# A change to a kernel

A Trainium2 kernel in Tile. Each change is traced through the code before it is run; then its result is given, and at the end why.

## The inputs

From the reference program:

~~~python
D_MODEL = 1024
BATCH = 1
SEQ = 1024
DEPTH = 1
D_PLE = 256
M_HEADS = 4
M_HEAD_DIM = 128
M_WIDTH = M_HEADS * M_HEAD_DIM
M_CONV = 5
M_CHUNK = 64
N_GATE = 4 * M_HEADS
A_HEADS = 8
A_KV_HEADS = 2
A_HEAD_DIM = 64
A_WIDTH = A_HEADS * A_HEAD_DIM
A_KV_WIDTH = A_KV_HEADS * A_HEAD_DIM
A_GROUP = A_HEADS // A_KV_HEADS
WINDOW = 128
A_BLOCK = 128
MIX_WIDTH = M_WIDTH + A_WIDTH
IN_WIDTH = 4 * M_WIDTH + N_GATE + A_WIDTH + 2 * A_KV_WIDTH
D_FF = ((-(-8 * D_MODEL // 3) + 255) // 256) * 256
ALPHA = (2 * DEPTH) ** 0.25
BETA = (8 * DEPTH) ** -0.25
LN_EPS = 1e-5
MH_EPS = 1e-6
kernel_name = "hybrid_mlstm_swa_deepnorm_encoder"
_first_inputs = setup_inputs
_narrow_inputs = setup_inputs
~~~

The reference program's inputs, by name, type and shape:

~~~text
x: float32 [1, 1024, 1024]
p: float32 [1, 1, 1024, 256]
w_in: float32 [1, 1024, 2832]
b_gate: float32 [1, 16]
conv_w: float32 [1, 5, 1024]
conv_b: float32 [1, 1024]
mlstm_norm_g: float32 [1, 512]
attn_sink: float32 [1, 8]
w_out: float32 [1, 1024, 1024]
ln1_g: float32 [1, 1024]
ln1_b: float32 [1, 1024]
w_ffn_in: float32 [1, 1024, 5632]
w_ffn_out: float32 [1, 2816, 1024]
ln2_g: float32 [1, 1024]
ln2_b: float32 [1, 1024]
w_ple_gate: float32 [1, 1024, 1024]
w_ple_proj: float32 [1, 256, 1024]
~~~

## The kernel

This version passes the check below. Parts that the changes do not touch are left out, as marked.

~~~python
from contextlib import ExitStack
import concourse.bass as bass
import concourse.tile as tile
from concourse import mybir
from concourse._compat import with_exitstack
F32 = mybir.dt.float32
F32R = mybir.dt.float32r
AF = mybir.ActivationFunctionType
ALU = mybir.AluOpType
AX = mybir.AxisListType
PSUM = bass.MemoryType.PSUM
DRAM = bass.MemoryType.DRAM
P = 128
D = 1024
S = 1024
KT = D // P
NT = S // P
MH = 4
AH = 8
FT = 22
ALPHA = 2.0 ** 0.25
LN_EPS = 1e-5
MH_EPS = 1e-6
BIG = 1e30
C0W = 272
RA = (1, 3, 1)
RM = 2.0
NPL = 2
@with_exitstack
def hybrid_layer(
    ctx: ExitStack,
    tc: tile.TileContext,
    xT, xn, pT, wc0, wqk, waq, wv, wo, wout, wffi, wffo, wpg, wpp,
    cols, bgate, sinkr, ln1g, ln1b, ln2g, ln2b, identd, nrd, maskd,
    out,
):
    nc = tc.nc
    pe, act, dve, pool = nc.tensor, nc.scalar, nc.vector, nc.gpsimd
    const = ctx.enter_context(tc.tile_pool(name="const", bufs=1))
    xp = ctx.enter_context(tc.tile_pool(name="xp", bufs=1))
    yp = ctx.enter_context(tc.tile_pool(name="yp", bufs=1))
    wp = ctx.enter_context(tc.tile_pool(name="wp", bufs=1))
    pj = ctx.enter_context(tc.tile_pool(name="pj", bufs=3, space=PSUM))
    dr = ctx.enter_context(tc.tile_pool(name="dr", bufs=1, space=DRAM))
    NX = 16
# ... lines 46 to 49 left out
    def section_sb(name):
        scope_s.close()
        cur["wk"] = scope_s.enter_context(tc.tile_pool(name="wk" + name, bufs=1, reuse_waits="tile"))
    def section_ps(name, psum):
        scope_p.close()
        cur["ps"] = scope_p.enter_context(tc.tile_pool(name="ps" + name, bufs=1, space=PSUM, reuse_waits="tile"))
        cur["psn"] = psum
    def section(name, psum):
        section_sb(name)
        section_ps(name, psum)
    def W(shape, dt, name, bufs=1, tag=None):
        return cur["wk"].tile(shape, dt, name=name, tag=tag or name, bufs=bufs)
    def X(shape, dt, name):
        return xp.tile(shape, dt, name=name, tag="X", bufs=NX)
    def Y(shape, dt, name):
        return yp.tile(shape, dt, name=name, tag="Y", bufs=8)
    def bank(name, tag):
        return cur["ps"].tile([P, 512], F32, name=name, tag=tag, bufs=cur["psn"][tag])
    def pjb(name):
        return pj.tile([P, 512], F32, name=name, tag="pj")
    def flat(t):
        return t.rearrange("p a b -> p (a b)")
    def split(dst_hi, dst_lo, src, eng_lo=None):
        act.copy(dst_hi, src)
        if eng_lo == "halves":
            for c in range(2):
                cs = slice(c * 512, c * 512 + 512)
                pool.tensor_tensor(dst_lo[:, cs], src[:, cs], dst_hi[:, cs].bitcast(F32), ALU.subtract)
            return
        (eng_lo or pool).tensor_tensor(dst_lo, src, dst_hi.bitcast(F32), ALU.subtract)
    def load_w(src, shape, name, eng_lo=None, raw=None):
        if raw is None:
            raw = wp.tile([P] + shape, F32, name="raw_" + name, tag="raw", bufs=2)
        nc.sync.dma_start(raw, src)
        hi = wp.tile([P] + shape, F32R, name="hi_" + name, tag="whi", bufs=4)
        lo = wp.tile([P] + shape, F32R, name="lo_" + name, tag="wlo", bufs=4)
        f = flat if len(shape) == 2 else (lambda t: t)
        split(f(hi), f(lo), f(raw), eng_lo)
        return hi, lo
    last = {}
    def mm3(o, ah, al, bh, bl, start, stop, goes_on=False):
        pe.matmul(o, ah, bh, start=start, stop=False, skip_group_check=goes_on)
        pe.matmul(o, ah, bl, start=False, stop=False, skip_group_check=goes_on)
        last["mm"] = pe.matmul(o, al, bh, start=False, stop=stop, skip_group_check=goes_on)
    fillers, running, done = [], [], set()
    def until(name):
        while name not in done:
            fill(1)
    def fill(n):
# ... lines 99 to 114 left out
    def fillr():
        owed[0] += RM
        fill(int(owed[0]))
        owed[0] -= int(owed[0])
    def drain(n=0):
        while len(fillers) + len(running) > n:
            fill(1)
    def filler(load, body):
        st = {}
        def once():
            if "w" not in st:
                st["w"] = load()
        return {"load": once, "body": lambda: body(st["w"])}
    def proj_T(src, name, evac):
        def body(w):
            wh, wl = w
            for hf in range(2):
                o = pjb("pj_" + name)
                for kt in range(KT):
                    kp, j = divmod(kt, 2)
                    mm3(o, wh[:, kt, :], wl[:, kt, :], xh[kp, hf][:, j, :], xl[kp, hf][:, j, :], kt == 0, kt == KT - 1)
                    yield 1
                evac(o, hf)
            done.add(name)
        return filler(lambda: load_w(src, [8, P], name), body)
    section("S", {"c": 5})
    one_c = const.tile([P, 1], F32, name="one_c")
# ... lines 142 to 144 left out
    c0_cuts = [(0, 2), (2, 5), (5, 8)]
    def load_x(kp, hf, eng_lo, halves=False):
        raw = W([P, 2, 512], F32, f"xraw{kp}{hf}", 11, "xraw")
        h = X([P, 2, 512], F32R, f"xh{kp}{hf}")
# ... lines 149 to 154 left out
        def half(j):
            nc.sync.dma_start(raw[:, j, :], xT[kp, hf][:, j, :])
            split(h[:, j, :], l[:, j, :], raw[:, j, :], eng_lo)
        return half
    def load_c0(i):
        a, b = c0_cuts[i]
        raw = W([P, b - a, C0W], F32, f"c0raw{i}", 11, "xraw")
# ... lines 162 to 164 left out
        hi = wp.tile([P, b - a, C0W], F32R, name="hi_c00", tag="whi", bufs=4)
        lo = wp.tile([P, b - a, C0W], F32R, name="lo_c00", tag="wlo", bufs=4)
        c0.append((hi, lo))
        def part(j):
            nc.sync.dma_start(raw[:, j, :], wc0[:, j, :])
            split(hi[:, j, :], lo[:, j, :], raw[:, j, :], dve)
        return part
    def c0_at(kt):
        for i, (a, b) in enumerate(c0_cuts):
            if a <= kt < b:
                return c0[i][0][:, kt - a, :], c0[i][1][:, kt - a, :]
    def xs(kt, t):
        hf, tt = divmod(t, 4)
        kp, j = divmod(kt, 2)
        s = slice(tt * P, (tt + 1) * P)
        return xh[kp, hf][:, j, s], xl[kp, hf][:, j, s]
    first = [load_c0(0)] + [load_x(0, hf, dve, True) for hf in range(2)]
    for j in range(2):
        for piece in first:
# ... lines 184 to 192 left out
    ident = const.tile([P, P], F32, name="ident")
    nc.sync.dma_start(ident, identd)
    bg = const.tile([P, 16], F32, name="bg")
    nc.sync.dma_start(bg, bgate.to_broadcast([P, 16]))
    colt = const.tile([P, 8, 8], F32, name="colt")
    nc.sync.dma_start(colt, cols)
    snk = const.tile([P, 4, 2], F32, name="snk")
    nc.sync.dma_start(snk.rearrange("p a b -> p (a b)"), sinkr.to_broadcast([P, 8]))
    mhalf = const.tile([P, 4], F32, name="mhalf")
    dve.memset(mhalf, -0.5)
    nsnk = const.tile([P, 4, 2], F32, name="nsnk")
# ... lines 204 to 206 left out
        def evac(o, hf):
            if hf == 0:
                q2[j] = [Y([P, S], F32R, f"q2_{j}_{i}") for i in range(2)]
                biasd[j] = W([P, 2, 384], F32, "bias", 1)
                for i in range(2):
                    dve.tensor_scalar(biasd[j][:, i, :], nr, float(2.0 ** -(j + 4 * i + 1)), None, ALU.mult)
            cs = slice(hf * 512, hf * 512 + 512)
            for i in range(2):
                src = o[i * 64:i * 64 + 64, :]
                act.activation(q2[j][i][0:64, cs], src, AF.Copy, scale=0.125)
                dve.scalar_tensor_tensor(q2[j][i][64:128, cs], src, 0.125, q2[j][i][0:64, cs].bitcast(F32), ALU.mult, ALU.subtract)
        return proj_T(waq[j], f"aq{j}", evac)
    qk = {}
    def qk_tile(ct):
        def evac(o, hf):
            if hf == 0:
                pre = qk["pre", ct] = prep.tile([P, S + 4], F32, name="pre", tag="pre")
# ... lines 224 to 238 left out
    for kt in range(KT):
# ... lines 240 to 246 left out
    prep = scope_c.enter_context(tc.tile_pool(name="prep", bufs=1, reuse_waits="tile"))
# ... lines 248 to 252 left out
    GI = W([P, 2, MH, NT], F32, "GI")
    GF = W([P, 2, MH, NT], F32, "GF")
# ... lines 255 to 265 left out
    for hf in range(2):
# ... lines 267 to 327 left out
    mc = gB[:G64, 280:284]
# ... lines 329 to 335 left out
    mwd = dr.tile([2, MH, NT, 2, P], F32, name="mwd")
# ... lines 337 to 347 left out
    gcol = const.tile([P, 4, 64], F32, name="gcol")
# ... lines 349 to 352 left out
    mixa = dr.tile([2, 2, 2, P, S], F32, name="mixa")
    vd = dr.tile([NT, P, 512], F32, name="vd")
    vu = []
    for kp in range(4):
        raw = wp.tile([P, 2, 512], F32, name=f"vraw{kp}", tag="raw", bufs=2)
# ... lines 358 to 360 left out
    def v_tile(t):
        def body(w):
            o = pjb("pn_v")
            for kt in range(KT):
                ah, al = xs(kt, t)
                kp, j = divmod(kt, 2)
                mm3(o, ah, al, vu[kp][0][:, j, :], vu[kp][1][:, j, :], kt == 0, kt == KT - 1)
                yield 1
            vo = W([P, 512], F32, "vo", 1)
            act.copy(vo, o)
            nc.sync.dma_start(vd[t], vo)
        return filler(lambda: None, body)
    ed, etd, opd = {}, {}, {}
    def span(n):
        k0, k1 = max(0, n - 1), min(NT, n + 2)
        return k0, k1, (k1 - k0) * P
    def scores(j, n):
        until(f"aq{j}")
        k0, k1, L = span(n)
# ... lines 380 to 400 left out
        k0, k1, L = span(n)
# ... lines 402 to 413 left out
        k0, k1, L = span(n)
# ... lines 415 to 447 left out
    def o_tile(h):
        def evac(o, hf):
            if hf == 0:
                sod[h] = Y([P, S], F32, f"so{h}")
            act.activation(sod[h][:, hf * 512:hf * 512 + 512], o, AF.Sigmoid)
        return proj_T(wo[h], f"o{h}", evac)
    hsd = {}
    def mlstm_head(h):
# ... lines 456 to 463 left out
        for hf in range(2):
# ... lines 465 to 497 left out
        for hf in range(2):
# ... lines 499 to 520 left out
            for cc in range(4):
# ... lines 522 to 524 left out
                for d in range(2):
                    no_c = c == (0, 7)[d]
                    o = nd[:, d * 129:d * 129 + 129]
                    pe.matmul(o, pw[d][:, cc, :], va, start=True, stop=no_c)
                    if not no_c:
                        pe.matmul(o, qw[d][:, cc, :], Cs[d][:, c, :], start=False, stop=True)
                ndv = nd[:, 0:258].rearrange("p (d e) -> p d e", e=129)
                den = W([P, 2, 2], F32, "den", 4)
                dve.tensor_copy(den[:, 0, :], ndv[:, :, 128])
                dve.scalar_tensor_tensor(den[:, 1, :], den[:, 0, :], -1.0, den[:, 0, :], ALU.mult, ALU.max)
                dve.tensor_tensor(den[:, 1, :], den[:, 1, :], cFL.rearrange("p (d x) -> p d x", d=2)[:, :, h * 8 + c], ALU.max)
                dve.reciprocal(den[:, 1, :], den[:, 1, :])
                act.activation(hs[:, cc, :], ndv[:, 0, 0:128], AF.Copy, scale=den[:, 1, 0:1])
                dve.scalar_tensor_tensor(hs[:, cc, :], ndv[:, 1, 0:128], den[:, 1, 1:2], hs[:, cc, :], ALU.mult, ALU.add)
                dve.bn_stats(bs[:, cc, :], hs[:, cc, :])
                dve.bn_aggr(mv[:, cc, :], bs[:, cc, :])
                fillr()
            rs = W([P, 4], F32, "rs", 2)
            dve.tensor_scalar(rs, mv[:, :, 1], MH_EPS, None, ALU.add)
            pool.tensor_tensor(rs, rs, mhalf, ALU.pow)
            for cc in range(4):
                dve.tensor_scalar(hs[:, cc, :], hs[:, cc, :], mv[:, cc, 0:1], rs[:, cc:cc + 1], ALU.subtract, ALU.mult)
            hsd[h, hf] = hs
    def gated(h):
        until(f"o{h}")
        so = sod[h]
        for hf in range(2):
            hs = hsd[h, hf]
            tr = bank("tr", "ma")
            for cc in range(4):
                pe.transpose(tr[:, cc * P:(cc + 1) * P], hs[:, cc, :], ident)
            ss = so[:, hf * 512:hf * 512 + 512]
            dve.scalar_tensor_tensor(ss, tr, colt[:, h, 6:7], ss, ALU.mult, ALU.mult)
            fillr()
    def finish(h, hf):
        hp, hj = divmod(h, 2)
        if hj == 0:
            mh[hp, hf] = X([P, 2, 512], F32R, f"mh{hp}{hf}")
            ml[hp, hf] = X([P, 2, 512], F32R, f"ml{hp}{hf}")
        split(mh[hp, hf][:, hj, :], ml[hp, hf][:, hj, :], sod[h][:, hf * 512:hf * 512 + 512], dve)
    ya = [None] * NT
    stat, x1h, x1l = {}, {}, {}
    def out_proj(t, nh, kps, u, first):
        hf, tt = divmod(t, 4)
        s = slice(tt * P, (tt + 1) * P)
        o = pjb("yo")
        for kp in kps:
            for j in range(2):
                mm3(o, mh[kp, hf][:, j, s], ml[kp, hf][:, j, s], u[nh, kp][0][:, j, :], u[nh, kp][1][:, j, :],
                    kp == kps[0] and j == 0, kp == kps[1] and j == 1)
                yield 1
        ys = ya[t][:, nh * 512:nh * 512 + 512]
        if first:
            dve.scalar_tensor_tensor(ys, ys, ALPHA, o, ALU.mult, ALU.add)
        else:
            dve.tensor_tensor(ys, ys, o, ALU.add)
            if nh == 0:
                stat[t] = W([P, 2, 6], F32, "st1", 8)
            dve.bn_stats(stat[t][:, nh, :], ys)
    def load_wout(kps, eng):
        return {(nh, kp): load_w(wout[nh, kp], [2, 512], f"wo{nh}{kp}", eng) for nh in range(2) for kp in kps}
    def out_att(u):
        for jp in range(2):
            for hf in range(2):
                mh[2 + jp, hf] = X([P, 2, 512], F32R, f"mh{2 + jp}{hf}")
                ml[2 + jp, hf] = X([P, 2, 512], F32R, f"ml{2 + jp}{hf}")
                for q, dst in enumerate((mh, ml)):
                    nc.sync.dma_start(dst[2 + jp, hf].bitcast(F32), mixa[q, jp, :, :, hf * 512:hf * 512 + 512].rearrange("j p s -> p j s"))
        for nh in range(2):
            for t in range(NT):
                if nh == 0:
                    ya[t] = Y([P, D], F32, f"y{t}")
                    nc.sync.dma_start(ya[t], xn[t])
                yield from out_proj(t, nh, (2, 3), u, True)
    fillers += [qk_tile(2), qk_tile(3), qk_tile(4), qk_tile(5), o_tile(0), qk_tile(6), qk_tile(7), o_tile(1), o_tile(2), o_tile(3),
                filler(lambda: load_wout((2, 3), pool), out_att)]
    for h in range(MH):
        mlstm_head(h)
# ... lines 603 to 605 left out
        for hf in range(2):
            finish(h, hf)
    gated(MH - 1)
    for hf in range(2):
        finish(MH - 1, hf)
    drain()
    scope_s.close()
    scope_c.close()
    section("F", {"xt": 2, "fo": 3})
    def F4(shape, dt, name):
        return W(shape, dt, name, 16, "F4")
    g1a = F4([P, D], F32, "g1a")
    nc.sync.dma_start(g1a, ln1g.to_broadcast([P, D]))
    b1a = F4([P, D], F32, "b1a")
    nc.sync.dma_start(b1a, ln1b.to_broadcast([P, D]))
    def ln1_norm(t):
        y = ya[t]
        mv = W([P, 2], F32, "mv1", 3)
        rs = W([P, 2], F32, "rs1", 3)
        dve.bn_aggr(mv, stat[t])
        dve.tensor_scalar(rs[:, 0:1], mv[:, 1:2], LN_EPS, None, ALU.add)
        pool.tensor_tensor(rs[:, 0:1], rs[:, 0:1], mhalf[:, 0:1], ALU.pow)
        dve.scalar_tensor_tensor(rs[:, 1:2], mv[:, 0:1], -1.0, rs[:, 0:1], ALU.mult, ALU.mult)
        for nh in range(2):
            ys = y[:, nh * 512:nh * 512 + 512]
            act.activation(ys, ys, AF.Identity, scale=rs[:, 0:1], bias=rs[:, 1:2])
            dve.tensor_tensor(ys, ys, g1a[:, nh * 512:nh * 512 + 512], ALU.mult)
            pool.tensor_tensor(ys, ys, b1a[:, nh * 512:nh * 512 + 512], ALU.add)
        nc.sync.dma_start(yd[t], y)
    def ln1_tr(t):
        hf, tt = divmod(t, 4)
        s = slice(tt * P, (tt + 1) * P)
        y = ya[t]
        if tt == 0:
            for kp in range(4):
                x1h[kp, hf] = (F4 if hf == 0 else X)([P, 2, 512], F32R, f"x1h{kp}{hf}")
                x1l[kp, hf] = (F4 if hf == 0 else X)([P, 2, 512], F32R, f"x1l{kp}{hf}")
        for q in range(2):
            tb = bank("x1t", "xt")
            for kk in range(4):
                kt = q * 4 + kk
                pe.transpose(tb[:, kk * P:(kk + 1) * P], y[:, kt * P:(kt + 1) * P], ident)
            for kk2 in range(2):
                kp = q * 2 + kk2
                tv = tb[:, kk2 * 256:kk2 * 256 + 256].rearrange("p (a b) -> p a b", b=P)
                act.copy(x1h[kp, hf][:, :, s], tv)
                dve.tensor_tensor(x1l[kp, hf][:, :, s], tv, x1h[kp, hf][:, :, s].bitcast(F32), ALU.subtract)
    yd = dr.tile([NT, P, D], F32, name="yd")
    u = load_wout((0, 1), dve)
    for t in range(4):
        list(out_proj(t, 0, (0, 1), u, False))
    for t in range(NT):
        list(out_proj(t, 1, (0, 1), u, False))
        if t < 4:
            list(out_proj(t + 4, 0, (0, 1), u, False))
        ln1_norm(t)
        if t >= 1:
            ln1_tr(t - 1)
    NPR = FT // 2
    HB = {1: 0, 2: 1, 7: 2, 6: 3, 5: 4, 4: 5, 3: 6}
    SB = {7: 0, 3: 1, 5: 2, 6: 3}
    hb = [dr.tile([7, P, 2, 512], F32, name=f"hb{q}") for q in range((NPR + 1) // 2)]
    sb = [dr.tile([4, P, 2, 512], F32, name=f"sb{q}") for q in range((NPR + 1) // 2)]
    hy = {}
    def hidden(i):
        r, k = divmod(i, 2)
        if k == 0:
            hy[r] = Y([P, 2, 512], F32, f"ya{r}"), Y([P, 2, 512], F32, f"yb{r}")
        return hy[r][0][:, k, :], hy[r][1][:, 1 - k, :]
    def to_dram(dst, m0, r, src):
        n = src.shape[1]
        nc.sync.dma_start(dst[r // 2][m0:m0 + n, :, r % 2, :].rearrange("m p c -> p m c"), src)
    def hidden_sums(r):
        ta, tb = hy[r]
        b00, b10, b11, b01 = ta[:, 0, :], ta[:, 1, :], tb[:, 0, :], tb[:, 1, :]
        tc_, td = Y([P, 2, 512], F32, f"yc{r}"), Y([P, 2, 512], F32, f"yd{r}")
        for dst, x, y_ in ((tc_[:, 0, :], b01, b11), (tc_[:, 1, :], b00, tc_[:, 0, :]),
                           (td[:, 0, :], b01, b00), (td[:, 1, :], b10, tc_[:, 1, :])):
            dve.tensor_tensor(dst, x, y_, ALU.subtract)
        to_dram(hb, 0, r, ta)
        to_dram(hb, 2, r, tc_)
        to_dram(hb, 4, r, td)
        to_dram(hb, 6, r, tb[:, 0:1, :])
    def weight_sums(r):
        a0, a1 = X([P, 2, 512], F32, f"sa{r}"), X([P, 2, 512], F32, f"sb{r}")
        nc.sync.dma_start(a0, wffo[r, 0])
        nc.sync.dma_start(a1, wffo[r, 1])
        x00, x01, x10, x11 = a0[:, 0, :], a0[:, 1, :], a1[:, 0, :], a1[:, 1, :]
        dve.tensor_tensor(x00, x10, x00, ALU.subtract)
        dve.tensor_tensor(x10, x10, x11, ALU.add)
        dve.tensor_tensor(x11, x00, x11, ALU.add)
        dve.tensor_tensor(x01, x01, x11, ALU.subtract)
        to_dram(sb, 0, r, a0)
        to_dram(sb, 2, r, a1)
    def blk(k, hf):
        return [(x1h[2 * k + q, hf], x1l[2 * k + q, hf]) for q in range(2)]
    def f32(t):
        return t.bitcast(F32)
    def ffn_plain(i, w, hf):
        b = []
        for q in range(2):
            o = pjb("fi")
            for kt in range(KT):
                kp, j = divmod(kt, 2)
                mm3(o, w[q][0][:, kt, :], w[q][1][:, kt, :], x1h[kp, hf][:, j, :], x1l[kp, hf][:, j, :], kt == 0, kt == KT - 1)
            b.append(o)
        g = hd[i][hf]
        act.activation(g, b[0], AF.Silu)
        dve.tensor_tensor(g, g, b[1], ALU.mult)
    def plain_w(i):
        return [load_w(wffi[i, q], [8, P], f"fi{i}{q}", "halves") for q in range(2)]
    def staging(shape, name, tag="raw", bufs=2):
        return wp.tile(shape, F32, name=name, tag=tag, bufs=bufs)
    def diff(new, plus, minus, name, engs, stage):
        r = []
        for q in range(2):
            h, l = new([P, 2, 512], F32R, f"{name}h{q}"), new([P, 2, 512], F32R, f"{name}l{q}")
            t = flat(stage([P, 2, 512], f"{name}s{q}"))
            eng = engs[q]
            eng.tensor_tensor(t, flat(f32(plus[q][0])), flat(f32(minus[q][0])), ALU.subtract)
            eng.tensor_tensor(t, t, flat(f32(plus[q][1])), ALU.add)
            eng.tensor_tensor(t, t, flat(f32(minus[q][1])), ALU.subtract)
            act.copy(flat(h), t)
            dve.tensor_tensor(flat(l), t, flat(f32(h)), ALU.subtract)
            r.append((h, l))
        return r
    def wino_w(i):
        rg = wp.tile([P, 8, P], F32, name=f"rg{i}", tag="raw", bufs=2)
        nc.sync.dma_start(rg, wffi[i, 0])
        ru = wp.tile([P, 8, P], F32, name=f"ru{i}", tag="raw", bufs=2)
        nc.sync.dma_start(ru, wffi[i, 1])
        def pair(k):
            return (wp.tile([P, 8, P], F32R, name=f"a{k}h{i}", tag="whi", bufs=4),
                    wp.tile([P, 8, P], F32R, name=f"a{k}l{i}", tag="wlo", bufs=4))
        lo, up = slice(0, 4), slice(4, 8)
        def tmp(name):
            return W([P, 4, P], F32, f"{name}{i}", 2, "tmp")
        def halves(pr, sl, src):
            split(pr[0][:, sl, :], pr[1][:, sl, :], src, dve)
        p1 = pair(1)
        split(flat(p1[0]), flat(p1[1]), flat(rg), dve)
        s3, s2 = tmp("s3"), tmp("s2")
        (dve if i == NPL else pool).tensor_tensor(s3, ru[:, lo, :], rg[:, lo, :], ALU.subtract)
        (dve if i == NPL else pool).tensor_tensor(s2, s3, ru[:, up, :], ALU.add)
        p4, p2, p3 = pair(4), pair(2), pair(3)
        halves(p4, lo, s3)
        s4 = tmp("s4")
        pool.tensor_tensor(s4, rg[:, up, :], s2, ALU.subtract)
        halves(p2, lo, s2)
        halves(p2, up, s4)
        s1 = tmp("s1")
        pool.tensor_tensor(s1, ru[:, lo, :], ru[:, up, :], ALU.add)
        halves(p3, up, s1)
        halves(p3, lo, ru[:, up, :])
        return (p1, 0), (p1, 4), (p2, 4), (p3, 0), (p3, 4), (p2, 0), (p4, 0)
    us = {}
    def ffn_wino(i, w):
        r, k = divmod(i, 2)
        ha, hb_ = hidden(i)
        if k == 0:
            us[r] = X([P, 2, 512], F32, f"us{r}")
        u = us[r][:, k, :]
        def prod(m, o, first):
            (pr, k0), bb = w[m - 1], bs[m - 1]
            for kt in range(4):
                q, j = divmod(kt, 2)
                mm3(o, pr[0][:, k0 + kt, :], pr[1][:, k0 + kt, :], bb[q][0][:, j, :], bb[q][1][:, j, :],
                    first and kt == 0, kt == 3, not first)
        oa, ob, oc = bank("ma", "w"), pjb("mb"), bank("mc", "w")
        od = pjb("md") if i == NPL else None
        prod(1, oa, True)
        act.copy(ha, oa)
        prod(2, ob, True)
        add(ha, ha, ob)
        act.activation(ha, ha, AF.Silu)
        if od is not None:
            prod(3, od, True)
            prod(5, oc, True)
            act.copy(u, oc)
        prod(6, oa, False)
        act.copy(hb_, oa)
        if od is None:
            prod(5, oc, True)
            act.copy(u, oc)
        prod(7, oa, False)
        add(u, u, oa)
        if od is None:
            prod(3, oc, False)
            add(hb_, hb_, oc)
        else:
            add(hb_, hb_, od)
            add(hb_, hb_, oc)
        act.activation(hb_, hb_, AF.Silu)
        dve.tensor_tensor(hb_, hb_, u, ALU.mult)
        prod(4, oa, False)
        dve.tensor_tensor(ha, ha, oa, ALU.mult)
    def add(dst, x, y_, eng=None):
        (eng or dve).tensor_tensor(dst, x, y_, ALU.add)
    w = [plain_w(i) for i in range(NPL)]
    ln1_tr(7)
    hd = [hidden(i) for i in range(NPL)]
    ffn_plain(0, w[0], 0)
    t1 = diff(X, blk(0, 1), blk(0, 0), "t1", (dve, dve), staging)
    t3 = diff(F4, blk(0, 1), blk(1, 1), "t3", (pool, pool), lambda sh, n: F4(sh, F32, n))
    t2 = diff(X, blk(1, 1), t1, "t2", (dve, dve), lambda sh, n: F4(sh, F32, n))
    t4 = diff(F4, blk(1, 0), t2, "t4", (dve, pool), lambda sh, n: X(sh, F32, n))
    ffn_plain(0, w[0], 1)
    for i in range(1, NPL):
        for hf in (1, 0):
            ffn_plain(i, w[i], hf)
    section_ps("G", {"w": 5})
    b11, b21, b22 = blk(0, 0), blk(1, 0), blk(1, 1)
    bs = [b11, b21, b22, t4, t1, t2, t3]
    hidden_sums(0)
    summed = 0
    for i in range(NPL, FT):
        ffn_wino(i, wino_w(i))
        if i % 2:
            hidden_sums(i // 2)
        while summed < min(NPR, (i - NPL + 1) * 2 // 3):
            weight_sums(summed)
            summed += 1
    ya = []
    for t in range(NT):
        ya.append(Y([P, D], F32, f"x1{t}"))
        nc.sync.dma_start(ya[t], yd[t])
    MORDER = (1, 2, 7, 6, 5, 3, 4)
    AOF = {1: (0, 0), 2: (0, 1), 7: (1, 0), 6: (1, 0), 5: (0, 0), 3: (0, 1), 4: (1, 1)}
    BOF = {1: (0, 0), 2: (1, 0), 7: (0, 1), 6: (0, 1), 5: (0, 0), 3: (1, 1), 4: (1, 0)}
    ASUM = {7: ((1, 0), (1, 0), (0, 0), ALU.subtract), 6: ((1, 0), (1, 0), (1, 1), ALU.add),
            5: ((0, 0), (0, 0), (1, 0), ALU.add), 3: ((0, 1), (0, 1), (1, 0), ALU.subtract)}
    BSUM = {7: ((0, 1), (0, 1), (1, 1), ALU.subtract), 6: ((0, 1), (0, 0), (0, 1), ALU.subtract),
            5: ((0, 0), (1, 1), (0, 1), ALU.subtract), 4: ((1, 0), (1, 0), (0, 1), ALU.subtract)}
    def block_sum(raws, what, u, eng):
        if what is not None:
            (dst, x, y_, op), (r, nj) = what, u
            eng.tensor_tensor(raws[dst][r][:, :nj, :], raws[x][r][:, :nj, :], raws[y_][r][:, :nj, :], op)
    def piece(new, raw, nj, name, eng):
        h, l = new(name)
        act.copy(h[:, :nj, :], raw[:, :nj, :])
        eng.tensor_tensor(l[:, :nj, :], raw[:, :nj, :], f32(h[:, :nj, :]), ALU.subtract)
        return h, l
    def wpair(name):
        return [wp.tile([P, 2, 512], F32R, name=f"{name}{c}", tag=f"w{c}", bufs=4) for c in ("hi", "lo")]
    def fpair(name):
        return [F4([P, 2, 512], F32R, f"{name}{c}") for c in ("hi", "lo")]
    def run(o, units, tts=range(4)):
        for ui, (a, b, nj) in enumerate(units):
            for j in range(nj):
                for tt in tts:
                    s = slice(tt * P, (tt + 1) * P)
                    mm3(o[tt], b[0][:, j, s], b[1][:, j, s], a[0][:, j, :], a[1][:, j, :],
                        ui == 0 and j == 0, ui == len(units) - 1 and j == nj - 1)
    def temps(new, name):
        ts = [new([P, 2, 512], F32, f"{name}{i}") for i in range(2)]
        return [ts[tt // 2][:, tt % 2, :] for tt in range(4)]
    def yv(nh, hf, tt):
        return ya[hf * 4 + tt][:, nh * 512:nh * 512 + 512]
    def load_h(new, src, name, eng):
        a, b = new(name)
        for j in range(2):
            raw = W([P, 512], F32, f"r_{name}{j}", 2, "tmp")
            nc.sync.dma_start(raw, src[:, j, :])
            split(a[:, j, :], b[:, j, :], raw, eng)
        return a, b
    def load_raw(new, src, name):
        t = new([P, 2, 512], F32, name)
        nc.sync.dma_start(t, src)
        return t
    def embed(g, nh, hf, tt):
        act.activation(g, g, AF.Sigmoid)
        o = pjb("plp")
        s = slice(tt * P, (tt + 1) * P)
        for j in range(2):
            mm3(o, pu[hf][0][:, j, s], pu[hf][1][:, j, s], wu[nh][0][:, j, :], wu[nh][1][:, j, :], j == 0, j == 1)
        dve.tensor_tensor(g, g, o, ALU.mult)
        ys = yv(nh, hf, tt)
        dve.scalar_tensor_tensor(ys, ys, ALPHA, g, ALU.mult, ALU.add)
    def tmpg(name):
        return W([P, 512], F32, name, 2, "tmp")
    rawg = {}
    for (nh, k), new in (((0, 0), X), ((0, 1), X), ((1, 0), staging), ((1, 1), F4)):
        rawg[nh, k] = [load_raw((lambda sh, dt, n: staging(sh, n)) if new is staging else new, wpg[nh, 2 * k + q], f"wpg{nh}{k}{q}")
                       for q in range(2)]
    pu, wu = {}, {}
    gs = {}
    for m in MORDER:
        for q in range(2):
            block_sum(rawg, ASUM.get(m), (q, 2), (dve, pool)[q])
        units = [(piece(wpair, rawg[AOF[m]][q], 2, f"g{m}{q}", (dve, pool)[q]), bs[m - 1][q], 2) for q in range(2)]
        o = [bank(f"pg{m}{tt}", "w") for tt in range(4)]
        run(o, units)
        if m == 1:
            gs["c"] = temps(F4, "pc")
        if m == 2:
            wu[0] = load_h(fpair, wpp[0], "wpp0", dve)
            pu[0] = load_h(fpair, pT[0], "p0", dve)
        if m == 7:
            gs["v"] = temps(F4, "pv")
            pu[1] = load_h(fpair, pT[1], "p1", pool)
            wu[1] = load_h(lambda n: [X([P, 2, 512], F32R, f"{n}{c}") for c in ("hi", "lo")], wpp[1], "wpp1", pool)
        cs, vs = gs["c"], gs.get("v")
        for tt in range(4):
            if m == 1:
                act.copy(cs[tt], o[tt])
            elif m == 2:
                e = tmpg("e2")
# ... lines 913 to 924 left out
            elif m == 3:
                add(cs[tt], cs[tt], o[tt])
                embed(cs[tt], 0, 1, tt)
            else:
                add(vs[tt], vs[tt], o[tt])
                embed(vs[tt], 1, 0, tt)
    g2b = staging([P, D], "g2b")
    nc.sync.dma_start(g2b, ln2g.to_broadcast([P, D]))
    b2b = staging([P, D], "b2b")
    nc.sync.dma_start(b2b, ln2b.to_broadcast([P, D]))
    AW = {1: (0, 0), 2: (0, 1), 4: (1, 1)}
    cnt = [0]
    def new_pair(name):
        cnt[0] += 1
        return (wpair if cnt[0] % 3 == 0 else fpair)(name)
    def unit(m, q):
        nj = min(2, NPR - 2 * q)
        xa = X([P, 2, 512], F32, f"fa{m}{q}")
        if m in AW:
            nh, k = AW[m]
            nc.sync.dma_start(xa[:, :nj, :], wffo[2 * q:2 * q + nj, nh, :, k, :].rearrange("r p c -> p r c"))
        else:
            nc.sync.dma_start(xa[:, :nj, :], sb[q][SB[m]][:, :nj, :])
        xb = X([P, 2, 512], F32, f"fb{m}{q}")
        nc.sync.dma_start(xb[:, :nj, :], hb[q][HB[m]][:, :nj, :])
        return piece(new_pair, xa, nj, f"wo{m}{q}", dve), piece(new_pair, xb, nj, f"ho{m}{q}", dve), nj
    def run_out(o, units, first, tts=range(4)):
        for ui, (a, b, nj) in enumerate(units):
            for j in range(nj):
                for tt in tts:
                    s = slice(tt * P, (tt + 1) * P)
                    mm3(o[tt], b[0][:, j, s], b[1][:, j, s], a[0][:, j, :], a[1][:, j, :],
                        first and ui == 0 and j == 0, ui == len(units) - 1 and j == nj - 1, not first)
    def ffn_out():
        for t in range(NT):
            stat[t] = W([P, 2, 6], F32, "st2", 8)
        oa = [bank(f"oa{tt}", "w") for tt in range(4)]
        ob = None
        dst = {1: (0, 0), 2: (0, 0), 6: (0, 1), 5: (1, 1), 7: (1, 1), 3: (0, 1), 4: (1, 0)}
        for m in (1, 2, 6, 5, 7, 3, 4):
            if m in (2, 5):
                ob = [pjb(f"ob{m}{tt}") if tt < 3 else bank(f"ob{m}{tt}", "w") for tt in range(4)]
            o = ob if m in (2, 5, 3) else oa
            units = [unit(m, q) for q in range((NPR + 1) // 2)]
            first = m in (1, 2, 5)
            if m != 4:
                run_out(o, units, first)
            nh, hf = dst[m]
            for tt in range(4):
                if m == 4:
                    run_out(o, units, first, [tt])
                y, t = yv(nh, hf, tt), hf * 4 + tt
                add(y, y, o[tt])
# ... lines 978 to 989 left out
        for nh in range(2):
# ... lines 991 to 1000 left out
    def a(n):
        return np.asarray(inp[n], dtype=np.float32)
# ... lines 1003 to 1014 left out
    def nat(w):
        return w.reshape(4, 2, P, -1, 512).transpose(3, 0, 2, 1, 4)
# ... lines 1017 to 1041 left out
_ORDER = ["xT", "xn", "pT", "wc0", "wqk", "waq", "wv", "wo", "wout", "wffi", "wffo", "wpg", "wpp",
          "cols", "bgate", "sinkr", "ln1g", "ln1b", "ln2g", "ln2b", "identd", "nrd", "maskd"]
def kernel(**inputs):
# ... lines 1045 to 1049 left out
    for name in _ORDER:
        arr = lay[name]
        arrays[f"in_{name}_dram"] = arr
        args.append(nc.dram_tensor(f"in_{name}_dram", arr.shape, F32, kind="ExternalInput").ap())
    args.append(nc.dram_tensor("out_0_dram", (S, D), F32, kind="ExternalOutput").ap())
# ... lines 1055 to 1059 left out
~~~

## The check

Each version is built for the chip and then run in the instruction-level simulator with its race detector on. The run must end, and the outputs must be finite and agree with the reference within bounds. A version can fail by a data race, a semaphore race, a deadlock, NaN or inf, wrong values, a read of memory that it has not written, or a refusal by the build. The simulator fills memory that was never written with NaN and refuses most reads of bytes that still belong to an earlier tile. Tile gives a tile its slot at its first write; tiles of one tag take their slots in the order in which the code first writes them, while other ready work may be reordered; a deadlock over slots is found when the kernel is built.

## Change 1, to the kernel above

~~~diff
--- before.py
+++ after.py
@@ -25,7 +25,6 @@
 C0W = 272
 RA = (1, 3, 1)
 RM = 2.0
-NPL = 2
 @with_exitstack
 def hybrid_layer(
     ctx: ExitStack,
@@ -591,7 +590,7 @@
                 for q, dst in enumerate((mh, ml)):
                     nc.sync.dma_start(dst[2 + jp, hf].bitcast(F32), mixa[q, jp, :, :, hf * 512:hf * 512 + 512].rearrange("j p s -> p j s"))
         for nh in range(2):
-            for t in range(NT):
+            for t in (4, 5, 6, 7, 0, 1, 2, 3):
                 if nh == 0:
                     ya[t] = Y([P, D], F32, f"y{t}")
                     nc.sync.dma_start(ya[t], xn[t])
@@ -611,7 +610,7 @@
     drain()
     scope_s.close()
     scope_c.close()
-    section("F", {"xt": 2, "fo": 3})
+    section("F", {"w": 5})
     def F4(shape, dt, name):
         return W(shape, dt, name, 16, "F4")
     g1a = F4([P, D], F32, "g1a")
@@ -632,24 +631,61 @@
             dve.tensor_tensor(ys, ys, g1a[:, nh * 512:nh * 512 + 512], ALU.mult)
             pool.tensor_tensor(ys, ys, b1a[:, nh * 512:nh * 512 + 512], ALU.add)
         nc.sync.dma_start(yd[t], y)
+    def new_block(news, name):
+        return [(new([P, 2, 512], F32R, f"{name}h{q}"), new([P, 2, 512], F32R, f"{name}l{q}")) for q, new in enumerate(news)]
+    def tr_block(src, blk, tt, late=False):
+        s = slice(tt * P, (tt + 1) * P)
+        tb = pjb("x1s") if late else bank("x1t", "w")
+        for kk in range(4):
+            pe.transpose(tb[:, kk * P:(kk + 1) * P], src[:, kk * P:(kk + 1) * P], ident)
+        for q in range(2):
+            tv = tb[:, q * 256:q * 256 + 256].rearrange("p (a b) -> p a b", b=P)
+            act.copy(blk[q][0][:, :, s], tv)
+            dve.tensor_tensor(blk[q][1][:, :, s], tv, blk[q][0][:, :, s].bitcast(F32), ALU.subtract)
+    bx = {}
+    lohi = slice(0, 512), slice(512, 1024)
     def ln1_tr(t):
         hf, tt = divmod(t, 4)
-        s = slice(tt * P, (tt + 1) * P)
-        y = ya[t]
+        if t == 0:
+            bx["b11"], bx["b21"] = new_block((F4, F4), "b11"), new_block((F4, F4), "b21")
+        if t == 4:
+            bx["b22"] = new_block((F4, F4), "b22")
+        if hf == 0:
+            tr_block(ya[t][:, lohi[0]], bx["b11"], tt)
+            tr_block(ya[t][:, lohi[1]], bx["b21"], tt)
+        else:
+            tr_block(ya[t][:, lohi[1]], bx["b22"], tt)
+    def t_sums(tt):
+        y1, y2 = ya[tt], ya[tt + 4]
+        eng = dve if tt == 3 else pool
         if tt == 0:
-            for kp in range(4):
-                x1h[kp, hf] = (F4 if hf == 0 else X)([P, 2, 512], F32R, f"x1h{kp}{hf}")
-                x1l[kp, hf] = (F4 if hf == 0 else X)([P, 2, 512], F32R, f"x1l{kp}{hf}")
-        for q in range(2):
-            tb = bank("x1t", "xt")
-            for kk in range(4):
-                kt = q * 4 + kk
-                pe.transpose(tb[:, kk * P:(kk + 1) * P], y[:, kt * P:(kt + 1) * P], ident)
-            for kk2 in range(2):
-                kp = q * 2 + kk2
-                tv = tb[:, kk2 * 256:kk2 * 256 + 256].rearrange("p (a b) -> p a b", b=P)
-                act.copy(x1h[kp, hf][:, :, s], tv)
-                dve.tensor_tensor(x1l[kp, hf][:, :, s], tv, x1h[kp, hf][:, :, s].bitcast(F32), ALU.subtract)
+            bx["t1"], bx["t3"] = new_block((X, X), "t1"), new_block((X, X), "t3")
+        eng.tensor_tensor(y2[:, lohi[1]], y2[:, lohi[0]], y2[:, lohi[1]], ALU.subtract)
+        eng.tensor_tensor(y2[:, lohi[0]], y2[:, lohi[0]], y1[:, lohi[0]], ALU.subtract)
+        pool.tensor_tensor(y1[:, lohi[0]], y1[:, lohi[0]], y2[:, lohi[1]], ALU.subtract)
+        pool.tensor_tensor(y1[:, lohi[1]], y1[:, lohi[1]], y1[:, lohi[0]], ALU.subtract)
+        tr_block(y2[:, lohi[0]], bx["t1"], tt, tt == 3)
+        tr_block(y2[:, lohi[1]], bx["t3"], tt, tt == 3)
+    def t_sums_late():
+        bx["t2"], bx["t4"] = new_block((X, X), "t2"), new_block((F4, X), "t4")
+        for tt in range(4):
+            tr_block(ya[tt][:, lohi[0]], bx["t2"], tt, True)
+        for tt in range(4):
+            tr_block(ya[tt][:, lohi[1]], bx["t4"], tt, True)
+    def wino_w1(i, new):
+        rg, ru = new(f"rg{i}"), new(f"ru{i}")
+        nc.sync.dma_start(rg, wffi[i, 0])
+        nc.sync.dma_start(ru, wffi[i, 1])
+        p1 = w_pair(i, 1)
+        split(flat(p1[0]), flat(p1[1]), flat(rg), dve)
+        return rg, ru, p1
+    def w_pair(i, k):
+        return (wp.tile([P, 8, P], F32R, name=f"a{k}h{i}", tag="whi", bufs=4),
+                wp.tile([P, 8, P], F32R, name=f"a{k}l{i}", tag="wlo", bufs=4))
+    def raw8(name):
+        return wp.tile([P, 8, P], F32, name=name, tag="raw", bufs=2)
+    def raw8f(name):
+        return F4([P, 8, P], F32, name)
     yd = dr.tile([NT, P, D], F32, name="yd")
     u = load_wout((0, 1), dve)
     for t in range(4):
@@ -661,6 +697,12 @@
         ln1_norm(t)
         if t >= 1:
             ln1_tr(t - 1)
+        if t >= 6:
+            t_sums(t - 6)
+        if t == 3:
+            ws = [wino_w1(0, raw8), wino_w1(1, raw8f)]
+    ln1_tr(7)
+    t_sums(2)
     NPR = FT // 2
     HB = {1: 0, 2: 1, 7: 2, 6: 3, 5: 4, 4: 5, 3: 6}
     SB = {7: 0, 3: 1, 5: 2, 6: 3}
@@ -687,7 +729,7 @@
         to_dram(hb, 4, r, td)
         to_dram(hb, 6, r, tb[:, 0:1, :])
     def weight_sums(r):
-        a0, a1 = X([P, 2, 512], F32, f"sa{r}"), X([P, 2, 512], F32, f"sb{r}")
+        a0, a1 = F4([P, 2, 512], F32, f"sa{r}"), F4([P, 2, 512], F32, f"sb{r}")
         nc.sync.dma_start(a0, wffo[r, 0])
         nc.sync.dma_start(a1, wffo[r, 1])
         x00, x01, x10, x11 = a0[:, 0, :], a0[:, 1, :], a1[:, 0, :], a1[:, 1, :]
@@ -697,57 +739,20 @@
         dve.tensor_tensor(x01, x01, x11, ALU.subtract)
         to_dram(sb, 0, r, a0)
         to_dram(sb, 2, r, a1)
-    def blk(k, hf):
-        return [(x1h[2 * k + q, hf], x1l[2 * k + q, hf]) for q in range(2)]
     def f32(t):
         return t.bitcast(F32)
-    def ffn_plain(i, w, hf):
-        b = []
-        for q in range(2):
-            o = pjb("fi")
-            for kt in range(KT):
-                kp, j = divmod(kt, 2)
-                mm3(o, w[q][0][:, kt, :], w[q][1][:, kt, :], x1h[kp, hf][:, j, :], x1l[kp, hf][:, j, :], kt == 0, kt == KT - 1)
-            b.append(o)
-        g = hd[i][hf]
-        act.activation(g, b[0], AF.Silu)
-        dve.tensor_tensor(g, g, b[1], ALU.mult)
-    def plain_w(i):
-        return [load_w(wffi[i, q], [8, P], f"fi{i}{q}", "halves") for q in range(2)]
     def staging(shape, name, tag="raw", bufs=2):
         return wp.tile(shape, F32, name=name, tag=tag, bufs=bufs)
-    def diff(new, plus, minus, name, engs, stage):
-        r = []
-        for q in range(2):
-            h, l = new([P, 2, 512], F32R, f"{name}h{q}"), new([P, 2, 512], F32R, f"{name}l{q}")
-            t = flat(stage([P, 2, 512], f"{name}s{q}"))
-            eng = engs[q]
-            eng.tensor_tensor(t, flat(f32(plus[q][0])), flat(f32(minus[q][0])), ALU.subtract)
-            eng.tensor_tensor(t, t, flat(f32(plus[q][1])), ALU.add)
-            eng.tensor_tensor(t, t, flat(f32(minus[q][1])), ALU.subtract)
-            act.copy(flat(h), t)
-            dve.tensor_tensor(flat(l), t, flat(f32(h)), ALU.subtract)
-            r.append((h, l))
-        return r
-    def wino_w(i):
-        rg = wp.tile([P, 8, P], F32, name=f"rg{i}", tag="raw", bufs=2)
-        nc.sync.dma_start(rg, wffi[i, 0])
-        ru = wp.tile([P, 8, P], F32, name=f"ru{i}", tag="raw", bufs=2)
-        nc.sync.dma_start(ru, wffi[i, 1])
-        def pair(k):
-            return (wp.tile([P, 8, P], F32R, name=f"a{k}h{i}", tag="whi", bufs=4),
-                    wp.tile([P, 8, P], F32R, name=f"a{k}l{i}", tag="wlo", bufs=4))
+    def wino_w2(i, rg, ru, p1):
         lo, up = slice(0, 4), slice(4, 8)
         def tmp(name):
             return W([P, 4, P], F32, f"{name}{i}", 2, "tmp")
         def halves(pr, sl, src):
             split(pr[0][:, sl, :], pr[1][:, sl, :], src, dve)
-        p1 = pair(1)
-        split(flat(p1[0]), flat(p1[1]), flat(rg), dve)
         s3, s2 = tmp("s3"), tmp("s2")
-        (dve if i == NPL else pool).tensor_tensor(s3, ru[:, lo, :], rg[:, lo, :], ALU.subtract)
-        (dve if i == NPL else pool).tensor_tensor(s2, s3, ru[:, up, :], ALU.add)
-        p4, p2, p3 = pair(4), pair(2), pair(3)
+        pool.tensor_tensor(s3, ru[:, lo, :], rg[:, lo, :], ALU.subtract)
+        pool.tensor_tensor(s2, s3, ru[:, up, :], ALU.add)
+        p4, p2, p3 = w_pair(i, 4), w_pair(i, 2), w_pair(i, 3)
         halves(p4, lo, s3)
         s4 = tmp("s4")
         pool.tensor_tensor(s4, rg[:, up, :], s2, ALU.subtract)
@@ -757,72 +762,71 @@
         pool.tensor_tensor(s1, ru[:, lo, :], ru[:, up, :], ALU.add)
         halves(p3, up, s1)
         halves(p3, lo, ru[:, up, :])
-        return (p1, 0), (p1, 4), (p2, 4), (p3, 0), (p3, 4), (p2, 0), (p4, 0)
+        return {3: (p2, 4), 4: (p3, 0), 5: (p3, 4), 6: (p2, 0), 7: (p4, 0)}
     us = {}
-    def ffn_wino(i, w):
+    def prod(w, m, o, first):
+        (pr, k0), bb = w[m], bs[m]
+        for kt in range(4):
+            q, j = divmod(kt, 2)
+            mm3(o, pr[0][:, k0 + kt, :], pr[1][:, k0 + kt, :], bb[q][0][:, j, :], bb[q][1][:, j, :],
+                first and kt == 0, kt == 3, not first)
+    def wino_a(i, p1):
         r, k = divmod(i, 2)
         ha, hb_ = hidden(i)
         if k == 0:
             us[r] = X([P, 2, 512], F32, f"us{r}")
-        u = us[r][:, k, :]
-        def prod(m, o, first):
-            (pr, k0), bb = w[m - 1], bs[m - 1]
-            for kt in range(4):
-                q, j = divmod(kt, 2)
-                mm3(o, pr[0][:, k0 + kt, :], pr[1][:, k0 + kt, :], bb[q][0][:, j, :], bb[q][1][:, j, :],
-                    first and kt == 0, kt == 3, not first)
-        oa, ob, oc = bank("ma", "w"), pjb("mb"), bank("mc", "w")
-        od = pjb("md") if i == NPL else None
-        prod(1, oa, True)
+        w = {1: (p1, 0), 2: (p1, 4)}
+        oa, ob = bank("ma", "w"), pjb("mb")
+        prod(w, 1, oa, True)
         act.copy(ha, oa)
-        prod(2, ob, True)
+        prod(w, 2, ob, True)
         add(ha, ha, ob)
         act.activation(ha, ha, AF.Silu)
-        if od is not None:
-            prod(3, od, True)
-            prod(5, oc, True)
+        return ha, hb_, us[r][:, k, :], oa
+    def wino_b(i, w, ha, hb_, u, oa):
+        oc = bank("mc", "w")
+        if i == 0:
+            od = pjb("md")
+            prod(w, 3, od, True)
+            act.copy(hb_, od)
+            prod(w, 5, oc, True)
             act.copy(u, oc)
-        prod(6, oa, False)
-        act.copy(hb_, oa)
-        if od is None:
-            prod(5, oc, True)
+            add(hb_, hb_, oc)
+            t_sums_late()
+            bs[6], bs[4] = bx["t2"], bx["t4"]
+            prod(w, 6, oa, False)
+            add(hb_, hb_, oa)
+            prod(w, 7, oa, False)
+            add(u, u, oa)
+        else:
+            prod(w, 6, oa, False)
+            act.copy(hb_, oa)
+            prod(w, 5, oc, True)
             act.copy(u, oc)
-        prod(7, oa, False)
-        add(u, u, oa)
-        if od is None:
-            prod(3, oc, False)
-            add(hb_, hb_, oc)
-        else:
-            add(hb_, hb_, od)
+            prod(w, 7, oa, False)
+            add(u, u, oa)
+            prod(w, 3, oc, False)
             add(hb_, hb_, oc)
         act.activation(hb_, hb_, AF.Silu)
         dve.tensor_tensor(hb_, hb_, u, ALU.mult)
-        prod(4, oa, False)
+        prod(w, 4, oa, False)
         dve.tensor_tensor(ha, ha, oa, ALU.mult)
     def add(dst, x, y_, eng=None):
         (eng or dve).tensor_tensor(dst, x, y_, ALU.add)
-    w = [plain_w(i) for i in range(NPL)]
-    ln1_tr(7)
-    hd = [hidden(i) for i in range(NPL)]
-    ffn_plain(0, w[0], 0)
-    t1 = diff(X, blk(0, 1), blk(0, 0), "t1", (dve, dve), staging)
-    t3 = diff(F4, blk(0, 1), blk(1, 1), "t3", (pool, pool), lambda sh, n: F4(sh, F32, n))
-    t2 = diff(X, blk(1, 1), t1, "t2", (dve, dve), lambda sh, n: F4(sh, F32, n))
-    t4 = diff(F4, blk(1, 0), t2, "t4", (dve, pool), lambda sh, n: X(sh, F32, n))
-    ffn_plain(0, w[0], 1)
-    for i in range(1, NPL):
-        for hf in (1, 0):
-            ffn_plain(i, w[i], hf)
-    section_ps("G", {"w": 5})
-    b11, b21, b22 = blk(0, 0), blk(1, 0), blk(1, 1)
-    bs = [b11, b21, b22, t4, t1, t2, t3]
-    hidden_sums(0)
+    bs = {1: bx["b11"], 2: bx["b21"], 3: bx["b22"], 5: bx["t1"], 7: bx["t3"]}
+    w2 = {0: wino_w2(0, *ws[0])}
+    early = [wino_a(0, ws[0][2])]
+    t_sums(3)
+    early.append(wino_a(1, ws[1][2]))
     summed = 0
-    for i in range(NPL, FT):
-        ffn_wino(i, wino_w(i))
+    for i in range(FT):
+        if i > 1:
+            ws.append(wino_w1(i, raw8))
+            early.append(wino_a(i, ws[i][2]))
+        wino_b(i, w2[0] if i == 0 else wino_w2(i, *ws[i]), *early[i])
         if i % 2:
             hidden_sums(i // 2)
-        while summed < min(NPR, (i - NPL + 1) * 2 // 3):
+        while summed < min(NPR, (i - 1) * 2 // 3):
             weight_sums(summed)
             summed += 1
     ya = []
@@ -892,7 +896,7 @@
     for m in MORDER:
         for q in range(2):
             block_sum(rawg, ASUM.get(m), (q, 2), (dve, pool)[q])
-        units = [(piece(wpair, rawg[AOF[m]][q], 2, f"g{m}{q}", (dve, pool)[q]), bs[m - 1][q], 2) for q in range(2)]
+        units = [(piece(wpair, rawg[AOF[m]][q], 2, f"g{m}{q}", (dve, pool)[q]), bs[m][q], 2) for q in range(2)]
         o = [bank(f"pg{m}{tt}", "w") for tt in range(4)]
         run(o, units)
         if m == 1:
~~~

### Trace

1. The diff, hunk by hunk.
   - `NPL` goes.
   - `out_att` walks t as 4..7, 0..3 (Y tag, `xn` loads).
   - Section F opens with `{"w": 5}`, so there are 5 "w" banks beside 3 "pj" banks.
   - `ln1_tr` now fills only b11, b21 and b22 (F4). `t_sums` and `t_sums_late` form t1, t3, t2 and t4 from rows of `ya` (X, F4, "w" and "pj" banks).
   - `wino_w1`, `w_pair`, `raw8` and `raw8f` are new (raw, whi, wlo, F4 tags).
   - The LN1 loop gains `t_sums(t - 6)` and `ws`, then `ln1_tr(7)` and `t_sums(2)`.
   - `weight_sums` moves from X to F4.
   - `ffn_plain`, `diff`, `blk` and `wino_w` go. `wino_w2`, `prod`, `wino_a` and `wino_b` come.
   - The driver runs all i in 0..21, and `bs` becomes a dictionary.
   - The gate stage reads `bs[m][q]`.

2. The `out_att` order. `ya[t] = Y(...)` is still written once per t under `nh == 0` before its `out_proj`, and nh = 1 does not reuse it early. Eight rows take the 8 Y slots as earlier Y tiles free. Every later read is by index t, so the order changes no value.

3. PSUM. "w" 5 + "pj" 3 = 8 banks. `cur["psn"]` is now `{"w": 5}` until the end, and the removed `section_ps("G", {"w": 5})` had given the same count to the later stages. No printed line still asks for "xt" or "fo". Lines of `ffn_out` are left out, but they already ran under the G section.

4. Do the in-place sums destroy rows still needed? `t_sums(0)` runs at t = 6, after `ln1_tr(4)` at t = 5 and `ln1_tr(0)` at t = 1. `t_sums(1)` runs at t = 7, after `ln1_tr(5)` at t = 6. `t_sums(2)` and `t_sums(3)` follow `ln1_tr(6)` and `ln1_tr(7)`. The store `nc.sync.dma_start(yd[t], y)` precedes each in code, so the tracked write-after-read holds it. Rows are read back from `yd`, not from the overwritten tiles.

5. The algebra. y2hi becomes y2lo - y2hi = t3. y2lo becomes y2lo - y1lo = t1. y1lo becomes y1lo - t3, which equals the old b22 - t1 = t2. y1hi becomes b21 - t2 = t4. The keys match the old list: 4 is t4, 5 is t1, 6 is t2, 7 is t3.
   In `wino_b(0)`, `hb_` = p3 + p5 + (p1 + p6) and `u` = p5 + (p1 + p6 + p7), as before. Keys 6 and 4 of `bs` are set by `bs[6], bs[4] = bx["t2"], bx["t4"]` before product 6 is traced. The values are right.

6. whi/wlo slots (4 each). `load_wout((0, 1))` takes all 4. At t = 3 the nh = 0 pairs are done after `out_proj(7, 0)`, so p1 of i = 0 and i = 1 get slots. In `wino_w2(0)`, p4 and p2 take the nh = 1 slots freed after t = 7, and p3 must wait for one. The next release is p1 of i = 0, after products 1 and 2 in `wino_a(0)`, which need p1, b11, b21, a "w" bank and a "pj" bank but not p3. Ready work may be reordered, so this does not stick.

7. Y slots. `ha` and `hb_` for i = 0 need two of the eight rows gone. `ya[4]` and `ya[5]` end with the transposes of `t_sums(0)` and `t_sums(1)`, neither of which needs `hidden(0)`. The rows `ya[0..3]` end in `t_sums_late`, before `hidden_sums(0)` needs its further tiles.

8. F4 slots (16). g1a, b1a = 2; b11, b21 = 8 (10); rg1, ru1 = 2 (12); b22 = 4 (16). The F4 half of t4, 2 tiles, reuses g1a and b1a once `ln1_norm(7)` is done. rg1 and ru1 end with `wino_w2(1)`. `weight_sums(0)` is called at i = 3 ((3 - 1) * 2 // 3 = 1), and all 11 are done at i = 18 (34 // 3 = 11). Two slots circulate, which is enough. Held through the FFN: 4 + 4 + 4 + 2 = 14.

9. X slots (`NX = 16`). `new_block` makes two tiles, h and l, per entry. t1 `(X, X)` = 4, t3 `(X, X)` = 4, t2 `(X, X)` = 4, t4 `(F4, X)` = 2, so 14 stay held. At their creation the 16 mh/ml tiles are draining: the 8 of `out_att` are free by then for t1 and t3, and the rest after t = 7. `us[r]` uses the remaining 2 slots in turn. The FFN fits.

10. Does the gate stage still fit in X? All of `bs` stays live there, because each block is read once more by `run(o, units)` at its m. The unchanged load list is `((0, 0), X), ((0, 1), X), ((1, 0), staging), ((1, 1), F4)`, two tiles each. X therefore needs 14 + 2 + 2 = 18 against 16. Before the change, X held b22, t1 and t2 = 12, so 12 + 4 = 16 fitted exactly.

11. Can two X slots free before `rawg[0, 1]` is needed? That load gets its slot at its first write, after `rawg[0, 0]` has taken the last two.
    - The `rawg[0, 0]` tiles are read at m = 1, then again at m = 5 by `ASUM` entry 5 and `AOF[5]`.
    - t3 is freed by m = 7, t2 by m = 6, t1 by m = 5, the X half of t4 by m = 4.
    - m = 1 and m = 2 read b11 and b21, which are F4, so they free no X slot.
    - `MORDER = (1, 2, 7, 6, 5, 3, 4)`, and `AOF[2] = (0, 1)`, so m = 2 reads `rawg[0, 1]`.

12. Might m = 7 run ahead of m = 2 and free t3? Its weights come from `piece(wpair, rawg[(1, 0)]...)`, and `wpair` allocates tags "whi" and "wlo". Tiles of one tag are first written in code order, so the g7 tiles wait for the g2 tiles. The g2 tiles are written by `act.copy(h[:, :nj, :], raw[:, :nj, :])` from `rawg[0, 1]`, which has no slot.
    The cycle closes: `rawg[0, 1]` waits for t3's release, t3 waits for the m = 7 matmuls, those wait for the g7 pieces, those wait for the g2 pieces, and those wait for `rawg[0, 1]`. Line order within m = 5, 6 and 4 puts those releases behind the same tags.

13. Other places. F4 at the gate stage is 14 + `rawg[1, 1]` 2 = 16, and b11 frees 4 after m = 1, so F4 does not jam by itself. The new pool operands are all SBUF. The PSUM reads in `tr_block` are by `act` and `dve`. Each new name is defined before its call.

14. Weighing. Values, row lifetimes, PSUM and the FFN slots hold. The X tag is over-subscribed by two tiles at the gate loads, with no schedule that frees them. It depends only on printed lines and should be found when the kernel is built, before any simulated access. The forecast is a slot deadlock.

Verdict before the run: it deadlocks (chance of passing: 4 in 100).

### Result

The version deadlocked.

~~~text
DeadlockException: Deadlock detected!
Tile g2b_8787 (needed by I-8788, InstDMACopy from kernel.py::936) is waiting for a slot of tag 'raw' of pool 'wp' (bufs=2); all of that tag's slots are held by wpg100_8103, wpg101_8105.
Tile wpg010_8099 (needed by I-8100, InstDMACopy from kernel.py::877) is waiting for a slot of tag 'X' of pool 'xp' (bufs=16); all of that tag's slots are held by t1h0_4768, t1h1_4770, t1l0_4769, t1l1_4771, t2h0_5036, t2h1_5038, t2l0_5037, t2l1_5039, t3h0_4772, t3h1_4774, t3l0_4773, t3l1_4775, t4h1_5042, t4l1_5043, wpg000_8095, wpg001_8097.
Tile p0hi_8247 (needed by I-8251, InstTensorCopy from kernel.py::72) is waiting for a slot of tag 'F4' of pool 'wkF' (bufs=16); all of that tag's slots are held by b21h0_4482, b21h1_4484, b21l0_4483, b21l1_4485, b22h0_4718, b22h1_4720, b22l0_4719, b22l1_4721, pc0_8171, pc1_8172, t4h0_5040, t4l0_5041, wpg110_8107, wpg111_8109, wpp0hi_8237, wpp0lo_8238.
If the tiles on a line above must be live at the same time, raise bufs= for their tag or give some of them another tag.
  line 1059, in kernel: with tile.TileContext(nc, schedule_with_timeline_sim=True) as tc:
~~~

## Trying a fix

Steps 10 to 12 found this fault. The 'X' line lists t1, t3 and t2 with four tiles each, two tiles of t4, then wpg000 and wpg001: 16 of 16, so wpg010 waits. The 'F4' and 'raw' lines show later stages queued behind it. The loads, pv and p1 must follow t3's move to X.

~~~diff
--- before.py
+++ after.py
@@ -854,4 +854,6 @@
     def fpair(name):
         return [F4([P, 2, 512], F32R, f"{name}{c}") for c in ("hi", "lo")]
+    def xpair(name):
+        return [X([P, 2, 512], F32R, f"{name}{c}") for c in ("hi", "lo")]
     def run(o, units, tts=range(4)):
         for ui, (a, b, nj) in enumerate(units):
@@ -889,5 +891,5 @@
         return W([P, 512], F32, name, 2, "tmp")
     rawg = {}
-    for (nh, k), new in (((0, 0), X), ((0, 1), X), ((1, 0), staging), ((1, 1), F4)):
+    for (nh, k), new in (((0, 0), X), ((0, 1), F4), ((1, 0), staging), ((1, 1), F4)):
         rawg[nh, k] = [load_raw((lambda sh, dt, n: staging(sh, n)) if new is staging else new, wpg[nh, 2 * k + q], f"wpg{nh}{k}{q}")
                        for q in range(2)]
@@ -906,6 +908,6 @@
             pu[0] = load_h(fpair, pT[0], "p0", dve)
         if m == 7:
-            gs["v"] = temps(F4, "pv")
-            pu[1] = load_h(fpair, pT[1], "p1", pool)
+            gs["v"] = temps(X, "pv")
+            pu[1] = load_h(xpair, pT[1], "p1", pool)
             wu[1] = load_h(lambda n: [X([P, 2, 512], F32R, f"{n}{c}") for c in ("hi", "lo")], wpp[1], "wpp1", pool)
         cs, vs = gs["c"], gs.get("v")
~~~

X starts the gates with 14 + 2 tiles, F4 with 14 + 2. b11's four slots serve rawg[1, 1] and pc, b21's four serve wpp0 and p0. t3's four X slots serve pv and p1, and t2's serve wpp1. With pv and p1 left in F4, nothing would free their slots in time. Pool sizes stay unchanged. The risks are left-out gate lines that take F4 or X tiles, and wrong values or a race that the build deadlock had hidden. Chance of passing: 85 in 100.

The patched version passed the check.

The run confirms the patched version for the check; it was not run on a chip. The patch cures the fault and keeps the change; `rawg[1, 1]` now waits for b11. "The loads, pv and p1 must follow t3's move to X" is wrong: `rawg[0, 1]` went to F4. "t3's four X slots serve pv and p1, and t2's serve wpp1" is false: the code writes p1 and `wpp1` first, so by the order of first writes those two take t3's four slots and pv takes slots that a later release frees. When pv is first written rests on left-out lines. Moving pv and p1 guessed at left-out lines and was not tested alone.

## Why change 1 failed

The deciding rule is in the check's text: tiles of one tag are first written in code order, so the pieces of m = 7 in whi/wlo cannot overtake those of m = 2. The releases of X therefore sit behind the load that needs them. Before the change X held b22, t1 and t2 at the gate stage, 12 tiles, so the 4 gate loads fitted its 16 slots.

On a chip. The build stops while the instructions are being ordered, so no program exists and nothing reaches a chip.

The trace in hindsight. The forecast of the trace was right, and steps 10 to 12 decided it.

Step 13 is unproven in "so F4 does not jam by itself": it counts 16 and the 4 freed by b11, but omits pc, `wpp0`, p0, pv and p1, 10 tiles, against 8 freed by b11 and b21 through m = 2. At m = 7 the code writes p1 before pv, so pv would then wait for b22 at m = 3; whether that jams rests on left-out lines and is not run.

Step 11, "read at m = 1, then again at m = 5", is incomplete: `ASUM[7]` reads `(0, 0)` at m = 7 too. The last use stays m = 5.

To carry over. When a change moves long-lived tiles between tags, re-add every tag at each later stage that still reads them, with that stage's unchanged loads, and check that what frees a slot does not itself wait on the tile that needs it.
